# A change to a kernel

A Trainium2 kernel in Tile. Each change is traced through the code before it is run; then its result is given, and at the end why.

## The inputs

From the reference program:

~~~python
D_MODEL = 1024
BATCH = 1
SEQ = 128
DEPTH = 2
DEC_BATCH = 1
DEC_SEQ = 512
PAST_LEN = 128
GRID_W = 64
D_MIX = D_MODEL
M_HEADS = 4
M_DK = 32
M_DV = 64
G_HEADS = 4
G_DK = 32
G_DV = 64
G_RANK = 16
G_TAU = 16.0
A_HEADS = 8
A_DNOPE = 64
A_DROPE = 32
A_DV = 64
A_DQ = 256
A_DC = 128
A_SCALE = (A_DNOPE + A_DROPE) ** -0.5
CHUNK = 64
Q_BLOCK = 128
ROPE_BASE = 10000.0
FFN_HIDDEN = ((8 * D_MODEL + 3 * 256 - 1) // (3 * 256)) * 256
ALPHA = (2 * DEPTH) ** 0.25
BETA = (8 * DEPTH) ** -0.25
IN_SPLITS = (M_HEADS * M_DK, M_HEADS * M_DK, M_HEADS * M_DV, M_HEADS * M_DV, 4 * M_HEADS,
             G_HEADS * G_DK, G_HEADS * G_DK, G_HEADS * G_DV, G_HEADS * G_DV, 2 * G_RANK,
             A_DQ, A_DC, A_DROPE)
IN_COLS = sum(IN_SPLITS)
kernel_name = 'hybrid_mlstm_gla_mla_diffusion_step'
~~~

## The kernel

This version passes the check below. Parts that the changes do not touch are left out, as marked.

~~~python
import numpy as np
import concourse.bass as bass
import concourse.tile as tile
from concourse import mybir
F32 = mybir.dt.float32
F32R = mybir.dt.float32r
U8 = mybir.dt.uint8
AF = mybir.ActivationFunctionType
ALU = mybir.AluOpType
AX = mybir.AxisListType
PSUM = bass.MemoryType.PSUM
DRAM = bass.MemoryType.DRAM
L = 2
D = 1024
NT = 5
FF = 2816
NM = FF // 128
# ... lines 18 to 24 stand in the diff
GO = (0, 256)
EXP_LN_SET = 6
def tcol(t):
    return (0, t * 128) if t < 2 else (1, (t - 2) * 128)
def build(nc, tc, I, O, dbg=None, layers=L, stop=None):
    V, S, P, T = nc.vector, nc.scalar, nc.gpsimd, nc.tensor
    def dma(out, in_):
        return nc.sync.dma_start(out=out, in_=in_)
    def pool(name, bufs=1, **kw):
        return tc.tile_pool(name=name, bufs=bufs, reuse_waits="tile", **kw)
    def act(out, in_, f, **kw):
        return S.activation(out=out, in_=in_, func=f, **kw)
    def tt(out, a, b, op, e=V):
        return e.tensor_tensor(out=out, in0=a, in1=b, op=op)
    def ts(out, a, s1, s2, o0, o1=None, e=V):
        if o1 is None:
            return e.tensor_scalar(out, a, s1, None, op0=o0)
        return e.tensor_scalar(out, a, s1, s2, op0=o0, op1=o1)
    def stt(out, a, s, b, o0, o1, e=V):
        return e.scalar_tensor_tensor(out=out, in0=a, scalar=s, in1=b, op0=o0, op1=o1)
    def mm(out, lhsT, rhs, start=True, stop=True):
        return T.matmul(out, lhsT, rhs, start=start, stop=stop)
    def mm3(out, a, b, start, stop):
        mm(out, a[0], b[0], start, False)
        mm(out, a[0], b[1], False, False)
        mm(out, a[1], b[0], False, stop)
    def show(name, ap):
        if dbg is not None:
            dbg(name, ap)
    def load_set(k):
        return S.add_instruction(mybir.InstLoadActFuncSet(name=nc.get_next_instruction_name(), act_func_set_id=k))
    ADD, SUB, MUL, MAX, MIN = ALU.add, ALU.subtract, ALU.mult, ALU.max, ALU.min
    from contextlib import ExitStack
    top = ExitStack()
# ... lines 59 to 73 stand in the diff
        r = raw()
        dma(r[:, :n] if len(src.shape) == 2 else
            r[:, :n].rearrange("p (a b) -> p a b", a=src.shape[1]), src)
        h = wp.tile([128, 1024], F32R, tag="wh", bufs=SPL, name="wh")
        l = wp.tile([128, 1024], F32R, tag="wl", bufs=SPL, name="wl")
        act(h[:, :n], r[:, :n], AF.Copy)
        tt(l[:, :n], r[:, :n], h[:, :n].bitcast(F32), SUB)
# ... lines 81 to 87 stand in the diff
    lvm = cst.tile([128, 5, 32], U8, name="lvm")
    lvf = raw("lvf")[:, :160].rearrange("p (a b) -> p a b", a=5)
    dma(lvf, I["c_lvm"])
    V.tensor_copy(lvm, lvf)
    dg2 = cst.tile([128, 32], F32, name="dg2")
    dma(dg2, I["c_dg2"])
# ... lines 94 to 107 left out
    act(scT[:, :, 0:2], cT, AF.Silu)
    tc.keep_in_program_order(load_set(EXP_LN_SET))
    grow = dram.tile([L, 2, 2, 1024], F32, name="grow")
    xsp = dram.tile([NT, 128, 1024], F32, name="xsp")
    modT = {}
    def ada(l, grp):
# ... lines 114 to 120 stand in the diff
                r = raw()
                dma(r, I["w_ada"][l, k * 128:(k + 1) * 128, grp * 2048 + hf * 1024: grp * 2048 + (hf + 1) * 1024])
                rs.append(r)
# ... lines 124 to 138 stand in the diff
        parts = {0: ((0, 0), (1, 2)), 1: ((2, 2),), 2: ((3, 0),)}[grp]
        for part, j0 in parts:
            V.tensor_copy(mt[:, part].rearrange("p (j b) c -> p b j c", j=2), trv[:, :, j0:j0 + 2, 0:2])
        if grp:
# ... lines 143 to 148 stand in the diff
        A = cst.tile([128, 8, 2], F32, tag="affA", bufs=2, name="affA")
        B = cst.tile([128, 8, 2], F32, tag="affB", bufs=2, name="affB")
        sh, sc = mt[:, 2 * which], mt[:, 2 * which + 1]
        ts(A, sc, 1.0, None, ADD)
        if ln is None:
            V.tensor_copy(B, sh)
        else:
            g = cst.tile([128, 2, 8], F32, tag="lnfm", bufs=2, name="lnfm")
            dma(g, I["ln_fm"][ln[0], :, 2 * ln[1]:2 * ln[1] + 2, :])
            gg = g[:, 0].unsqueeze(2).to_broadcast([128, 8, 2])
# ... lines 159 to 163 left out
    def hT_tiles():
        return [(hp.tile([128, 8, GN[g]], F32R, tag=f"h{g}", name=f"h{g}"),
                 hp.tile([128, 8, GN[g]], F32R, tag=f"l{g}", name=f"l{g}")) for g in range(2)]
    def to_hT(z, t, AB, hT, tmp_pool):
        g, o = tcol(t)
        c = 0 if t == 0 else 1
        A, B = AB
        for hf in range(2):
            tr = pb("hTt")
            for j in range(4):
                k = hf * 4 + j
                T.transpose(tr[:, j * 128:(j + 1) * 128], z[:, k * 128:(k + 1) * 128], ident)
# ... lines 176 to 182 stand in the diff
    def rstd_small(out, a, tp, eps, n):
        pr = a.shape[0]
        ae = tp.tile([128, n], F32, tag=f"rs_a{n}", bufs=2, name="rs_a")[:pr]
        y = tp.tile([128, n], F32, tag=f"rs_y{n}", bufs=2, name="rs_y")[:pr]
        t1 = tp.tile([128, n], F32, tag=f"rs_t{n}", bufs=2, name="rs_t")[:pr]
        ts(ae, a, eps, None, ADD)
        act(y, ae, AF.Ln)
        act(y, y, AF.Exp, scale=-0.5)
        tt(t1, y, y, MUL)
        stt(t1, t1, -0.5, ae, MUL, MUL)
        stt(out, t1, 1.5, y, ADD, MUL)
# ... lines 194 to 205 stand in the diff
        kg = pp.tile([128, 640], F32, name="kg")
        gv = pp.tile([128, NT, 256], F32, name="gv")
        gn = pp.tile([128, 512], F32, name="gn")
        dma(gn, I["gn"][l:l + 1, :].to_broadcast([128, 512]))
        b2 = pp.tile([128, 256], F32, name="b2")
        dma(b2, I["g_b2"][l:l + 1, :].to_broadcast([128, 256]))
# ... lines 212 to 218 stand in the diff
            for g in range(2):
                acc = pa("acc")
                h, lo = hT[g]
# ... lines 222 to 238 stand in the diff
        km = mp.tile([128, 640], F32, name="km")
        v1 = mp.tile([128, NT, 4, 65], F32, name="v1")
        P.memset(v1[:, :, :, 64:65], 1.0)
# ... lines 242 to 251 stand in the diff
        F_, I_ = row("rowF"), row("rowI")
        P.memset(F_, 0.0)
        P.memset(I_, 0.0)
        gb = mp.tile([64, 2], F32, name="gbias")
        dma(gb, I["gbias"][l])
        fl = lambda a: a.rearrange("p a b -> p (a b)")
        for dst, src, r in ((I_, 96, 0), (F_, 100, 0), (I_, 104, 32), (F_, 108, 32)):
# ... lines 259 to 264 left out
        act(e_, e_, AF.Ln, bias=1.0)
# ... lines 266 to 280 left out
        mo = mp.tile([64, NT], F32, name="mo")
# ... lines 282 to 309 left out
        for i, (src, sc) in enumerate(((I_, -1.0), (e_, KSC), (eg, 1.0))):
            tr = pb("tokT")
# ... lines 312 to 333 left out
        for t in range(NT):
            tr = pb("kT")
# ... lines 336 to 358 left out
        mouts = {}
        ssq = pp.tile([128, NT, 2, 4], F32, name="ssq")
        for t in range(NT):
# ... lines 362 to 374 left out
            for p in range(2):
                sq = pq("qk")
# ... lines 377 to 396 left out
            tt(hs, hr[:, 0, :, 0:64], hr[:, 1, :, 0:64], ADD)
            mean = mp.tile([128, 4], F32, tag="mean", bufs=2, name="mean")
            V.tensor_reduce(mean, hs, AX.X, ADD)
            ts(mean, mean, -1.0 / 64, None, MUL)
            hc = mouts[t] = pp.tile([128, 4, 64], F32, tag="hc", bufs=NT, name="hc")
            tt(hc, hs, mean.unsqueeze(2).to_broadcast([128, 4, 64]), ADD)
# ... lines 403 to 412 stand in the diff
        Stt = {}
        for d in range(2):
            for j in range(1, 5):
                Stt[d, j] = gp.tile([128, 256], F32, name=f"S{d}{j}")
                if j == 1:
# ... lines 418 to 424 stand in the diff
            z = pb("z")
            mm(z[:, :256], misc[64:96, c], gw2[64:96, :])
            zb = gp.tile([128, 256], F32, tag="zb", bufs=2, name="zb")
            ze = gp.tile([128, 256], F32, tag="ze", bufs=2, name="ze")
            tt(zb, z[:, :256], b2, ADD)
            stt(ze, zb, -1.0, zb, MUL, MIN)
            act(ze, ze, AF.Exp)
            act(ze, ze, AF.Ln, bias=1.0)
            stt(zb, zb, 0.0, ze, MIN, SUB)
            lgh = gp.tile([128, 256], F32R, tag="lgh", bufs=2, name="lgh")
            lgl = gp.tile([128, 256], F32R, tag="lgl", bufs=2, name="lgl")
# ... lines 436 to 442 stand in the diff
                    mm(ep[:, :384], lgh[:, d * 128:(d + 1) * 128], w, True, False)
                    mm(ep[:, :384], lgl[:, d * 128:(d + 1) * 128], w, False, True)
                    act(Ed[:, 3 * s3:3 * s3 + 3], ep[:, :384].rearrange("p (a b) -> p a b", a=3), AF.Exp, scale=1.0 / 16)
                E.append(Ed)
            qh[t] = gp.tile([128, 2, 128], F32, tag="qh", bufs=NT, name="qh")
            kh[t] = gp.tile([128, 2, 128], F32, tag="kh", bufs=NT, name="kh")
            kx = gp.tile([128, 2, 128], F32, tag="kx", bufs=1, name="kx")
            for d in range(2):
                tt(kx[:, d], kg[:, c], E[d][:, 8], MUL)
                tt(qh[t][:, d], qg[:, c], E[d][:, 7], MUL)
            V.tensor_copy(totd[:, t, 0:1], E[0][:, 7, 127:128])
            V.tensor_copy(totd[:, t, 1:2], E[1][:, 7, 0:1])
            tr = pb("khT")
# ... lines 456 to 463 stand in the diff
                k_, q_ = kg[:, c], qg[:, c]
                tt(v(Xk[:, i], 0), v(E[0][:, i], 0), v(k_, 0), MUL, e=P)
                tt(v(Xk[:, i], 1), v(E[1][:, i], 1), v(k_, 1), MUL, e=P)
                tt(v(Xq[:, i], 1), v(E[0][:, i], 1), v(q_, 1), MUL)
                tt(v(Xq[:, i], 0), v(E[1][:, i], 0), v(q_, 0), MUL)
            A = At[t] = gp.tile([128, 4, 128], F32, tag="At", bufs=NT, name="At")
            for p in range(2):
# ... lines 471 to 488 left out
                tt(ac, lv[:, :, 256:288], dg2.unsqueeze(1).to_broadcast([128, 2, 32]), MUL)
                for i in range(5):
                    V.copy_predicated(ac, lvm[:, i].unsqueeze(1).to_broadcast([128, 2, 32]),
                                      lv[:, :, 96 + 32 * i:128 + 32 * i])
                for b in range(4):
                    o = slice(32 * b, 32 * b + 32)
# ... lines 495 to 500 stand in the diff
                t = pos2tile(d, j)
                U = pb("U2")
                mm(U[:, :256], kh[t][:, d], gv[:, t])
                for h in range(4):
                    r = slice(32 * h, 32 * h + 32)
                    cc = slice(64 * h, 64 * h + 64)
                    if j == 0:
                        V.tensor_copy(Sout[r, d], U[r, cc])
                    else:
# ... lines 510 to 526 stand in the diff
            if t:
                for d in range(2):
                    j = t if d == 0 else 5 - t
# ... lines 530 to 622 stand in the diff
        tt(krt, misc[32:64, 128:640], cs[32:64, 1], MUL)
        tt(kr[:, 256:768], kr[:, 256:768], krt, ADD)
        wuq = [wsplit(I["w_uq"][l, k]) for k in range(2)]
        def q_tile(m, evac):
            for g in range(2):
                acc = pa("qacc")
                c = slice(GO[g], GO[g] + GN[g])
                w = slice(m * 128, (m + 1) * 128)
                for k in range(2):
                    mm3(acc[:, :GN[g]], (wuq[k][0][:, w], wuq[k][1][:, w]), (cq[0][:, k, c], cq[1][:, k, c]), k == 0, k == 1)
# ... lines 633 to 639 stand in the diff
            tt(b[:, 128:640], b[:, 128:640], cs[:, 1], MUL)
            tt(a[:, 128:640], a[:, 128:640], b[:, 128:640], ADD)
        wkv = wsplit(I["w_ukv"][l])
        for kt in range(6):
            acc = pa("vacc")
# ... lines 645 to 651 stand in the diff
            Qh = [ap.tile([96, 640], F32, tag="Qh", bufs=3, name="Qh") for _ in range(2)]
            Kh = [ap.tile([96, 768], F32, tag="Kh", bufs=3, name="Kh") for _ in range(2)]
            def evq(acc, c):
                act(Qh[0][0:64, c], acc[0:64, :], AF.Copy, scale=ASC)
                act(Qh[1][0:64, c], acc[64:128, :], AF.Copy, scale=ASC)
            q_tile(p, evq)
            w = slice(p * 128, (p + 1) * 128)
            for cc in range(2):
                acc = pa("kacc")
# ... lines 661 to 668 left out
            Ps = {}
            for hh in range(2):
                h = 2 * p + hh
                for t in range(1, NT):
                    sp = pq("sp")
                    for cc in range(2):
# ... lines 675 to 681 stand in the diff
            sp = pb("spp")
            for hh in range(2):
                mm(sp[:, hh * 128:(hh + 1) * 128], Qh[hh][:, 0:128], Kh[hh][:, 0:128])
            nm = ap.tile([128, 2], F32, tag="nm2", bufs=2, name="nm2")
            V.tensor_reduce(nm, sp[:, 0:256].rearrange("p (a b) -> p a b", a=2), AX.X, MAX, negate=True)
            Pp = ap.tile([128, 256], F32, tag="Pp", bufs=2, name="Pp")
# ... lines 688 to 709 stand in the diff
            PTp = ap.tile([128, 256], F32, tag="PTp", bufs=2, name="PTp")
            V.tensor_copy(PTp, tr[:, 0:256])
            Op = pb("Op")
            for hh in range(2):
                h = 2 * p + hh
# ... lines 715 to 728 stand in the diff
            show(f"att{p}", on)
            for g in range(2):
                mh, ml = mixT[g]
                hsplit(mh[:, 4 + p], ml[:, 4 + p], on[:, GO[g]:GO[g] + GN[g]])
# ... lines 733 to 742 stand in the diff
            wh, wl = wsplit(src, 512 * len(ks))
            if ui >= tail:
                held.append((wh, wl, ks))
                continue
            for i, k in enumerate(ks):
                c = slice(512 * i, 512 * i + 512)
                for t in range(NT):
                    mm3(tl[t], lhs(k, t), (wh[:, c], wl[:, c]), k == 0, False)
        for t in range(NT):
            for wh, wl, ks in held:
                for i, k in enumerate(ks):
                    c = slice(512 * i, 512 * i + 512)
                    mm3(tl[t], lhs(k, t), (wh[:, c], wl[:, c]), k == 0, k == nk - 1)
            evac(tl[t], t)
    def norm_rows(fp, x, t, st):
        mv = fp.tile([128, 2], F32, tag="mv", bufs=2, name="mv")
# ... lines 759 to 767 stand in the diff
            dma(x[t], xsrc(t))
        def bcast_rows(n):
            gt = fp.tile([128, 2, 1024], F32, tag="grow", bufs=1, name="grow")
            for c in range(2):
                dma(gt[:, c], grow[l, n, c:c + 1].to_broadcast([128, 1024]))
            lw = fp.tile([128, 2, 1024], F32, tag="lrow", bufs=1, name="lrow")
# ... lines 774 to 776 left out
        def evac_to_x(gt, hf, first, stats):
            def f(acc, t):
                c = slice(hf * 512, hf * 512 + 512)
                tmp = fp.tile([128, 512], F32, tag="etmp", bufs=2, name="etmp")
                tt(tmp, acc, gt[:, 0 if t == 0 else 1, c], MUL)
                if first:
                    stt(x[t][:, c], x[t][:, c], ALPHA, tmp, MUL, ADD)
                else:
                    tt(x[t][:, c], x[t][:, c], tmp, ADD)
                if stats is not None:
                    V.bn_stats(stats[t][:, hf], x[t][:, c])
            return f
        gt, lw = bcast_rows(0)
        st = [fp.tile([128, 2, 6], F32, tag="st", bufs=NT, name="st") for t in range(NT)]
# ... lines 791 to 793 left out
        AB = affine(l, 1, (l, 0))
        hh = None
        for hf in range(2):
            units = [(I["w_out"][l, hf, u], (2 * u, 2 * u + 1)) for u in range(4)]
            b_form(units, lhs_mix, 8, evac_to_x(gt, hf, True, st))
        hh = hT_tiles()
# ... lines 800 to 806 left out
        gt, lw = bcast_rows(1)
        st = [fp.tile([128, 2, 6], F32, tag="st", bufs=NT, name="st") for t in range(NT)]
        m0 = 0
        for ci, nm_ in enumerate(CHUNKS):
            gT = {}
            for m in range(m0, m0 + nm_):
                wg = wsplit(I["w_gate"][l, m])
                wu = wsplit(I["w_up"][l, m])
# ... lines 815 to 833 stand in the diff
                return gT[m0 + k][0][:, t * 128:(t + 1) * 128], gT[m0 + k][1][:, t * 128:(t + 1) * 128]
            last = ci == len(CHUNKS) - 1
            for hf in range(2):
                units = []
                for u in range(0, nm_, 2):
                    ks = tuple(range(u, min(u + 2, nm_)))
# ... lines 840 to 843 left out
        if l + 1 < layers:
            AB = affine(l + 1, 0, (l, 1))
            hn = hT_tiles()
        for t in range(NT):
            norm_rows(fp, x[t], t, st[t])
# ... lines 849 to 882 stand in the diff
    W = np.zeros((128, 2, NSEG, 128), np.float32)
    tau = np.arange(128)[:, None]
    t = np.arange(128)[None, :]
    for i, h in enumerate(LEVELS):
# ... lines 887 to 895 left out
def _consts():
# ... lines 897 to 903 left out
    for lo, col in ((0, 0), (32, 127)):
# ... lines 905 to 917 left out
    for ax, pv in enumerate((pos // 64, pos % 64)):
        ang = pv.astype(f)[None, :] * inv[:, None]
        cc, ss = np.cos(ang).astype(f), np.sin(ang).astype(f)
# ... lines 921 to 924 left out
def layout(x):
# ... lines 926 to 933 left out
    mq, mk, mv, mo, mg, gq, gk, gv, gg, ga, acq, ackv, akr = np.split(w, sp, axis=2)
    sw = np.concatenate([np.arange(8, 16), np.arange(0, 8), np.arange(24, 32), np.arange(16, 24)])
    def mt(a):
        return a.reshape(L, 8, 128, a.shape[2]).transpose(0, 2, 1, 3).reshape(L, 128, -1)
    o["w_inA"] = np.stack([mt(a) for a in (acq[..., :128], acq[..., 128:], ackv, mq, mk, gq, gk)], 1)
    o["w_inM"] = mt(np.concatenate([akr, akr[..., sw], ga, mg], 2))
# ... lines 940 to 946 stand in the diff
    gb[:, 32:36, 0], gb[:, 32:36, 1] = b[:, 8:12], b[:, 12:16]
    o["gbias"] = gb
    o["gn"] = np.concatenate([x["m_norm_g"], x["g_norm_g"]], 1)
    w2 = np.zeros((L, 32, 256), f)
# ... lines 951 to 982 left out
OUTS = [("yp", (128, D)), ("ys", (512, D)), ("C", (L, 2, 4, 32, 64)), ("n", (L, 2, 4, 32)), ("m", (L, 2, 4)),
# ... lines 984 to 987 left out
def program(nc, arrays, **kw):
    I = {k: nc.dram_tensor(k, v.shape, mybir.dt.from_np(v.dtype), kind="ExternalInput").ap() for k, v in arrays.items()}
    O = {k: nc.dram_tensor("o_" + k, s, F32, kind="ExternalOutput").ap() for k, s in OUTS}
# ... lines 991 to 1003 left out
~~~

## The check

Each version is built for the chip and then run in the instruction-level simulator with its race detector on. The run must end, and the outputs must be finite and agree with the reference within bounds. A version can fail by a data race, a semaphore race, a deadlock, NaN or inf, wrong values, a read of memory that it has not written, or a refusal by the build. The simulator fills memory that was never written with NaN and refuses most reads of bytes that still belong to an earlier tile. Tile gives a tile its slot at its first write; tiles of one tag take their slots in the order in which the code first writes them, while other ready work may be reordered; a deadlock over slots is found when the kernel is built.

## Change 1, to the kernel above

~~~diff
--- before.py
+++ after.py
@@ -18,7 +18,7 @@
 ALPHA = (2 * L) ** 0.25
 KSC = 32 ** -0.5
 ASC = 96 ** -0.5
-CHUNKS = (8, 7, 7)
+CHUNKS = (11, 11)
 LEVELS = (64, 32, 16, 8, 4, 2, 1)
 NSEG = len(LEVELS) + 2
 GN = (256, 384)
@@ -59,15 +59,26 @@
     cst = top.enter_context(pool("cst"))
     wp = top.enter_context(pool("wp"))
     dram = top.enter_context(tc.tile_pool(name="dram", bufs=1, space=DRAM))
-    ps = top.enter_context(tc.tile_pool(name="ps", bufs=1, space=PSUM))
     hp = top.enter_context(pool("hp"))
+    ring = {}
+    def psum(name, **tags):
+        st = ExitStack()
+        p = st.enter_context(tc.tile_pool(name=name, bufs=1, space=PSUM, reuse_waits="tile"))
+        ring.clear()
+        for t, (n, w) in tags.items():
+            ring[t] = (p, n, w)
+        assert sum(n * w for n, w in tags.values()) <= 8
+        return st
+    def pt(t, name):
+        p, n, w = ring[t]
+        return p.tile([128, 512] if w == 1 else [128, w, 512], F32, tag=t, bufs=n, name=name)
     def pa(name="pa"):
-        return ps.tile([128, 512], F32, tag="a", bufs=2, name=name)
+        return pt("a", name)
     def pb(name="pb"):
-        return ps.tile([128, 512], F32, tag="b", bufs=2, name=name)
+        return pt("b", name)
     def pq(name="pq"):
-        return ps.tile([128, 2, 512], F32, tag="q", bufs=2, name=name)
-    RAW, SPL = 6, 4
+        return pt("q", name)
+    RAW, SPL = 4, 3
     def raw(name="raw"):
         return wp.tile([128, 1024], F32, tag="raw", bufs=RAW, name=name)
     def wsplit(src, n=1024):
@@ -81,7 +92,7 @@
         return h, l
     ident = cst.tile([128, 128], F32, name="ident")
     dma(ident, I["c_ident"])
-    ones = cst.tile([128, 128], F32, name="ones")
+    ones = cst.tile([128, 1], F32, name="ones")
     V.memset(ones, 1.0)
     maskT = cst.tile([128, 2, 128], F32, name="maskT")
     dma(maskT, I["c_mask"])
@@ -114,7 +125,7 @@
         if l not in modT:
             modT[l] = cst.tile([128, 4, 8, 2], F32, name=f"modT{l}")
         mt = modT[l]
-        acc = pa("ada")
+        acc = pt("c", "ada")
         for k in range(8):
             rs = []
             for hf in range(2):
@@ -124,15 +135,15 @@
             for j in range(4):
                 mm(acc[32 * j:32 * j + 32, :], scT[:, k, :], rs[j // 2][:, (j % 2) * 512:(j % 2) * 512 + 512],
                    k == 0, k == 7)
+            if k < 7:
+                yield
         bias = raw("adab")[:, :512]
         for j in range(4):
             dma(bias[32 * j:32 * j + 32, :],
-                I["b_ada"][l:l + 1, grp * 2048 + j * 512: grp * 2048 + (j + 1) * 512].partition_broadcast(32)
-                if False else
                 I["b_ada"][l:l + 1, grp * 2048 + j * 512: grp * 2048 + (j + 1) * 512].to_broadcast([32, 512]))
         rows = raw("adar")[:, :512]
         tt(rows, acc, bias, ADD)
-        tr = pb("adaT")
+        tr = pt("c", "adaT")
         for b in range(4):
             T.transpose(tr[:, b * 128:(b + 1) * 128], rows[:, b * 128:(b + 1) * 128], ident)
         trv = tr.rearrange("p (b j c) -> p b j c", b=4, j=4)
@@ -143,6 +154,7 @@
             j0 = 0 if grp == 1 else 2
             for j in range(2):
                 dma(grow[l, grp - 1, :, j * 512:(j + 1) * 512], rows[32 * (j0 + j):32 * (j0 + j) + 2, :])
+        yield
     lngb = {}
     def affine(l, which, ln):
         mt = modT[l]
@@ -176,7 +188,10 @@
             tmp = tmp_pool.tile([128, 4, 128], F32, tag="hTtmp", bufs=2, name="hTtmp")
             for j in range(4):
                 k = hf * 4 + j
-                ts(tmp[:, j], tr[:, j * 128:(j + 1) * 128], A[:, k, c:c + 1], B[:, k, c:c + 1], MUL, ADD)
+                if j % 2:
+                    act(tmp[:, j], tr[:, j * 128:(j + 1) * 128], AF.Identity, scale=A[:, k, c:c + 1], bias=B[:, k, c:c + 1])
+                else:
+                    ts(tmp[:, j], tr[:, j * 128:(j + 1) * 128], A[:, k, c:c + 1], B[:, k, c:c + 1], MUL, ADD)
             h, l = hT[g]
             act(h[:, hf * 4:hf * 4 + 4, o:o + 128], tmp, AF.Copy)
             tt(l[:, hf * 4:hf * 4 + 4, o:o + 128], tmp, h[:, hf * 4:hf * 4 + 4, o:o + 128].bitcast(F32), SUB)
@@ -194,12 +209,15 @@
     def hsplit(h, l, src):
         act(h, src, AF.Copy)
         tt(l, src, h.bitcast(F32), SUB)
-    def mixer(l, hT):
+    def mixer(l, hT, adas, pm0):
+        pm = pm0 if l == 0 else psum(f"ps_m{l}", q=(1, 2), a=(2, 1), b=(4, 1))
         lat = ExitStack()
         pr = lat.enter_context(pool(f"lat{l}", side="right"))
         acq = [pr.tile([128, 640], F32, name=f"acq{i}") for i in range(2)]
         akv = pr.tile([128, 640], F32, name="akv")
         misc = pr.tile([112, 640], F32, name="misc")
+        cq = (pr.tile([128, 2, 640], F32R, name="cqh"), pr.tile([128, 2, 640], F32R, name="cql"))
+        ckv = (pr.tile([128, 768], F32R, name="ckvh"), pr.tile([128, 768], F32R, name="ckvl"))
         persist = ExitStack()
         pp = persist.enter_context(pool(f"persist{l}"))
         qg = pp.tile([128, 640], F32, name="qg")
@@ -212,7 +230,11 @@
         gw2 = pp.tile([96, 256], F32, name="gw2")
         dma(gw2[64:96, :], I["g_w2"][l])
         ksc = pp.tile([128, 8], F32, name="ksc")
-        def a_tile(src, M, evac, n=1024):
+        def weave(n):
+            for _ in range(n):
+                next(adas, None)
+        def a_tile(src, M, evac, n=1024, wv=0):
+            weave(wv)
             wh, wl = wsplit(src, n)
             wh = wh[:, :n].rearrange("p (k m) -> p k m", k=8)
             wl = wl[:, :n].rearrange("p (k m) -> p k m", k=8)
@@ -222,17 +244,20 @@
                 for k in range(8):
                     mm3(acc[:M, :GN[g]], (wh[:, k], wl[:, k]), (h[:, k], lo[:, k]), k == 0, k == 7)
                 evac(acc[:M, :GN[g]], slice(GO[g], GO[g] + GN[g]))
-        def b_half(hf, evac):
-            ws = [wsplit(I["w_inB"][l, hf, u]) for u in range(4)]
+        def b_quarter(q, evac, wv=0):
+            ws = []
+            for u in range(2):
+                weave(wv)
+                ws.append(wsplit(I["w_inB"][l, q, u]))
             for t in range(NT):
                 g, o = tcol(t)
                 h, lo = hT[g]
                 acc = pa("accB")
                 for k in range(8):
-                    wh, wl = ws[k // 2]
-                    c = slice((k % 2) * 512, (k % 2) * 512 + 512)
-                    mm3(acc, (h[:, k, o:o + 128], lo[:, k, o:o + 128]), (wh[:, c], wl[:, c]), k == 0, k == 7)
-                evac(acc, t)
+                    wh, wl = ws[k // 4]
+                    c = slice((k % 4) * 256, (k % 4) * 256 + 256)
+                    mm3(acc[:, :256], (h[:, k, o:o + 128], lo[:, k, o:o + 128]), (wh[:, c], wl[:, c]), k == 0, k == 7)
+                evac(acc[:, :256], t)
         m1 = ExitStack()
         mp = m1.enter_context(pool(f"ml{l}"))
         qm = mp.tile([128, 640], F32, name="qm")
@@ -242,10 +267,7 @@
         a_tile(I["w_inM"][l], 112, lambda a, c: act(misc[:, c], a, AF.Copy), n=8 * 112)
         a_tile(I["w_inA"][l, 3], 128, lambda a, c: act(qm[:, c], a, AF.Copy))
         a_tile(I["w_inA"][l, 4], 128, lambda a, c: act(km[:, c], a, AF.Copy))
-        def ev0(acc, t):
-            act(v1[:, t, :, 0:64], acc[:, 0:256].rearrange("p (h v) -> p h v", h=4), AF.Copy)
-            V.tensor_copy(gv[:, t, :], acc[:, 256:512])
-        b_half(0, ev0)
+        b_quarter(0, lambda acc, t: act(v1[:, t, :, 0:64], acc.rearrange("p (h v) -> p h v", h=4), AF.Copy))
         R = [64, NT, 128]
         def row(name):
             return mp.tile(R, F32, name=name)
@@ -403,10 +425,11 @@
             act(hs, hc, AF.Square)
             V.tensor_reduce(ssq[:, t, 0], hs, AX.X, ADD)
         m1.close()
+        b_quarter(1, lambda acc, t: act(gv[:, t, :], acc, AF.Copy), wv=4)
         def evs(dst, sc=1.0):
             return lambda a, c: act(dst[:, c], a, AF.Copy, scale=sc)
-        a_tile(I["w_inA"][l, 5], 128, evs(qg, KSC))
-        a_tile(I["w_inA"][l, 6], 128, evs(kg))
+        a_tile(I["w_inA"][l, 5], 128, evs(qg, KSC), wv=4)
+        a_tile(I["w_inA"][l, 6], 128, evs(kg), wv=4)
         g1 = ExitStack()
         gp = g1.enter_context(pool(f"gla{l}"))
         At, qh, kh = {}, {}, {}
@@ -418,7 +441,6 @@
                     dma(Stt[d, j], I["sinit"][l, d])
                 else:
                     P.memset(Stt[d, j], 0.0)
-        gate = gp.tile([128, NT, 512], F32, name="gate")
         totd = gp.tile([128, NT, 2], F32, name="totd")
         for t in (0, 1, 4, 2, 3):
             c = slice(t * 128, (t + 1) * 128)
@@ -436,7 +458,7 @@
             hsplit(lgh, lgl, zb)
             E = []
             for d in range(2):
-                Ed = gp.tile([128, NSEG, 128], F32, tag=f"E{d}", bufs=1, name=f"E{d}")
+                Ed = gp.tile([128, NSEG, 128], F32, tag=f"E{d}", bufs=2, name=f"E{d}")
                 for s3 in range(3):
                     ep = pb("ep")
                     w = wseg[:, d, s3 * 384:(s3 + 1) * 384]
@@ -456,8 +478,8 @@
             for d in range(2):
                 T.transpose(tr[:, d * 128:(d + 1) * 128], kx[:, d], ident)
             act(kh[t], tr[:, :256].rearrange("p (d x) -> p d x", d=2), AF.Copy)
-            Xk = gp.tile([128, 7, 128], F32, tag="Xk", bufs=1, name="Xk")
-            Xq = gp.tile([128, 7, 128], F32, tag="Xq", bufs=1, name="Xq")
+            Xk = gp.tile([128, 7, 128], F32, tag="Xk", bufs=2, name="Xk")
+            Xq = gp.tile([128, 7, 128], F32, tag="Xq", bufs=2, name="Xq")
             for i, hw in enumerate(LEVELS):
                 def v(a, half):
                     return a.rearrange("p (n s h) -> p n s h", s=2, h=hw)[:, :, half]
@@ -495,6 +517,49 @@
                     ob = slice(32 * (b ^ 1), 32 * (b ^ 1) + 32)
                     act(A[o, hs2, ob], lv[o, :, 64:96], AF.Copy)
                     P.tensor_copy(A[o, hs2, o], ac[o])
+        a_tile(I["w_inA"][l, 0], 128, evs(acq[0]), wv=4)
+        a_tile(I["w_inA"][l, 1], 128, evs(acq[1]), wv=4)
+        a_tile(I["w_inA"][l, 2], 128, evs(akv), wv=4)
+        agn = pr.tile([128, 3], F32, name="agn")
+        dma(agn, I["agn"][l])
+        def sqt(src):
+            a = pr.tile([128, 640], F32, tag="sq2", bufs=1, name="sq2")
+            act(a, src, AF.Square)
+            return a
+        ssp = pa("ssp")
+        for i, (srcs, off) in enumerate(((acq, 0), ([akv], 5))):
+            sq = [sqt(a) for a in srcs]
+            for t in range(NT):
+                for j, a in enumerate(sq):
+                    mm(ssp[:, off + t:off + t + 1], a[:, t * 128:(t + 1) * 128], ones[:, 0:1], j == 0, j == len(sq) - 1)
+        ra_ = pr.tile([128, 10], F32, name="ra_")
+        ts(ra_[:, 0:5], ssp[:, 0:5], 1.0 / 256, None, MUL)
+        ts(ra_[:, 5:10], ssp[:, 5:10], 1.0 / 128, None, MUL)
+        rr = pr.tile([128, 10], F32, name="rr")
+        rstd_small(rr, ra_, pr, 1e-6, 10)
+        def scaled(dst, src, g, cc):
+            for t0, n in ((0, 4), (4, 1)):
+                R_ = pa("Rb")
+                for i in range(n):
+                    T.transpose(R_[:, i * 128:(i + 1) * 128],
+                                rr[:, cc + t0 + i:cc + t0 + i + 1].to_broadcast([128, 128]), ident)
+                c = slice(t0 * 128, (t0 + n) * 128)
+                stt(dst[:, c], src[:, c], g, R_[:, :n * 128], MUL, MUL)
+        for i in range(2):
+            scaled(acq[i], acq[i], agn[:, i:i + 1], 0)
+            hsplit(cq[0][:, i], cq[1][:, i], acq[i])
+        scaled(akv, akv, agn[:, 2:3], 5)
+        nc_ = pr.tile([128, 128], F32, name="nc_")
+        dma(nc_, I["ckvT"][l])
+        for dst, src in ((slice(0, 128), akv[:, 0:128]), (slice(128, 256), nc_), (slice(256, 768), akv[:, 128:640])):
+            hsplit(ckv[0][:, dst], ckv[1][:, dst], src)
+        tr = pa("ckT")
+        T.transpose(tr[:, 0:128], akv[:, 0:128], ident)
+        T.transpose(tr[:, 128:160], misc[0:32, 0:128], ident[0:32, 0:32])
+        cko = pr.tile([128, 160], F32, name="cko")
+        V.tensor_copy(cko, tr[:, 0:160])
+        dma(O["ckv"][l], cko[:, 0:128])
+        dma(O["kr"][l], cko[:, 128:160])
         Sout = gp.tile([128, 2, 64], F32, name="Sout")
         for j in range(0, 4):
             for d in range(2):
@@ -510,17 +575,6 @@
                         stt(Stt[d, j + 1][r, cc], Stt[d, j][r, cc], totd[r, t, d:d + 1], U[r, cc], MUL, ADD)
                 if j == 0:
                     dma(O["S"][l, d].rearrange("h d v -> (h d) v"), Sout[:, d])
-        def ev1(acc, t):
-            gt = gate[:, t]
-            e = gp.tile([128, 512], F32, tag="sge", bufs=2, name="sge")
-            act(e, acc, AF.Exp, scale=-1.0)
-            ts(e, e, 1.0, None, ADD)
-            V.reciprocal(gt, e)
-            tt(gt[:, 256:512], acc[:, 256:512], gt[:, 256:512], MUL)
-            tt(gt, gt, gn, MUL, e=P)
-        b_half(1, ev1)
-        mixT = hT_tiles()
-        show("gate", gate)
         gos = {}
         for t in range(NT):
             o = pb("go")
@@ -530,93 +584,58 @@
                     mm(o[:, :256], qh[t][:, d], Stt[d, j], d == 0, False)
             for h in range(4):
                 mm(o[:, 64 * h:64 * h + 64], At[t][:, h], gv[:, t, 64 * h:64 * h + 64], not t, not t or h == 3)
-            go = gos[t] = gp.tile([128, 4, 64], F32, tag="go", bufs=3, name="go")
+            go = gos[t] = gp.tile([128, 4, 64], F32, tag="go", bufs=NT, name="go")
             V.tensor_copy(go, o[:, :256].rearrange("p (h v) -> p h v", h=4))
-            sqr = gp.tile([128, 4, 64], F32, tag="sqr", bufs=2, name="sqr")
+            sqr = gp.tile([128, 4, 64], F32, tag="sqr", bufs=1, name="sqr")
             act(sqr, go, AF.Square)
             V.tensor_reduce(ssq[:, t, 1], sqr, AX.X, ADD)
             rs = gp.tile([128, 8], F32, tag="rs8", bufs=2, name="rs8")
             a8 = gp.tile([128, 8], F32, tag="a8", bufs=2, name="a8")
             ts(a8, ssq[:, t].rearrange("p a b -> p (a b)"), 1.0 / 64, None, MUL)
             rstd_small(rs, a8, gp, 1e-6, 8)
-            mx = gp.tile([128, 2, 4, 64], F32, tag="mx", bufs=2, name="mx")
-            tt(mx[:, 0], mouts[t], rs[:, 0:4].unsqueeze(2).to_broadcast([128, 4, 64]), MUL)
-            tt(mx[:, 1], go, rs[:, 4:8].unsqueeze(2).to_broadcast([128, 4, 64]), MUL)
-            mxf = mx.rearrange("p a h v -> p (a h v)")
-            tt(mxf, mxf, gate[:, t], MUL, e=P)
-            show(f"mix{t}", mxf)
+            for i, src in enumerate((mouts[t], go)):
+                tt(src, src, rs[:, 4 * i:4 * i + 4].unsqueeze(2).to_broadcast([128, 4, 64]), MUL)
+                tt(src, src, gn[:, i * 256:(i + 1) * 256].rearrange("p (h v) -> p h v", h=4), MUL, e=P)
+        mixs = {}
+        def evg(q):
+            def f(acc, t):
+                e = gp.tile([128, 256], F32, tag="sge", bufs=2, name="sge")
+                act(e, acc, AF.Exp, scale=-1.0)
+                ts(e, e, 1.0, None, ADD)
+                V.reciprocal(e, e)
+                if q:
+                    tt(e, acc, e, MUL)
+                src = (mouts[t], gos[t])[q].rearrange("p h v -> p (h v)")
+                tt(src, src, e, MUL)
+                show(f"mix{q}{t}", src)
+                mixs[q, t] = src
+            return f
+        b_quarter(2, evg(0), wv=4)
+        b_quarter(3, evg(1), wv=4)
+        weave(100)
+        mixT = hT_tiles()
+        for t in range(NT):
             tr = pb("mxT")
             for k in range(4):
-                T.transpose(tr[:, k * 128:(k + 1) * 128], mxf[:, k * 128:(k + 1) * 128], ident)
+                T.transpose(tr[:, k * 128:(k + 1) * 128], mixs[k // 2, t][:, (k % 2) * 128:(k % 2) * 128 + 128], ident)
             g, of = tcol(t)
             mh, ml = mixT[g]
             act(mh[:, 0:4, of:of + 128], tr.rearrange("p (k x) -> p k x", k=4), AF.Copy)
             tt(ml[:, 0:4, of:of + 128], tr.rearrange("p (k x) -> p k x", k=4),
                mh[:, 0:4, of:of + 128].bitcast(F32), SUB)
-        a_tile(I["w_inA"][l, 0], 128, evs(acq[0]))
-        a_tile(I["w_inA"][l, 1], 128, evs(acq[1]))
-        a_tile(I["w_inA"][l, 2], 128, evs(akv))
         g1.close()
         persist.close()
+        pm.close()
+        pm = psum(f"ps_a{l}", q=(2, 2), a=(1, 1), b=(2, 1), o=(1, 1))
         at = ExitStack()
         ap = at.enter_context(pool(f"att{l}"))
-        cq = (ap.tile([128, 2, 640], F32R, name="cqh"), ap.tile([128, 2, 640], F32R, name="cql"))
-        ckv = (ap.tile([128, 768], F32R, name="ckvh"), ap.tile([128, 768], F32R, name="ckvl"))
-        kr = ap.tile([32, 768], F32, name="kr")
         qr = [ap.tile([128, 640], F32, name=f"qr{r}") for r in range(2)]
         Vt = ap.tile([128, 6, 512], F32, name="Vt")
         sums = ap.tile([128, NT, 8], F32, name="sums")
-        lr = ExitStack()
-        gp = lr.enter_context(pool(f"lr{l}"))
-        agn = gp.tile([128, 3], F32, name="agn")
-        dma(agn, I["agn"][l])
-        sq2 = [gp.tile([128, 640], F32, tag="sq2", bufs=2, name="sq2") for _ in range(2)]
-        act(sq2[0], acq[0], AF.Square)
-        act(sq2[1], acq[1], AF.Square)
-        ssp = pb("ssp")
-        for t in range(NT):
-            c = slice(t * 128, (t + 1) * 128)
-            mm(ssp[:, t:t + 1], sq2[0][:, c], ones[:, 0:1], True, False)
-            mm(ssp[:, t:t + 1], sq2[1][:, c], ones[:, 0:1], False, True)
-        sq3 = gp.tile([128, 640], F32, tag="sq2", bufs=2, name="sq3")
-        act(sq3, akv, AF.Square)
-        for t in range(NT):
-            c = slice(t * 128, (t + 1) * 128)
-            mm(ssp[:, 5 + t:6 + t], sq3[:, c], ones[:, 0:1])
-        ra_ = gp.tile([128, 10], F32, name="ra_")
-        ts(ra_[:, 0:5], ssp[:, 0:5], 1.0 / 256, None, MUL)
-        ts(ra_[:, 5:10], ssp[:, 5:10], 1.0 / 128, None, MUL)
-        rr = gp.tile([128, 10], F32, name="rr")
-        rstd_small(rr, ra_, gp, 1e-6, 10)
-        Rq = pq("Rq")
-        Rk = pq("Rk")
-        for t in range(NT):
-            for Rx, cc in ((Rq, t), (Rk, 5 + t)):
-                dst = Rx[:, 0, t * 128:(t + 1) * 128] if t < 4 else Rx[:, 1, 0:128]
-                T.transpose(dst, rr[:, cc:cc + 1].to_broadcast([128, 128]), ident)
-        nq = gp.tile([128, 640], F32, name="nq")
-        for src, Rx, gi, (dh, dl) in ((acq[0], Rq, 0, (cq[0][:, 0], cq[1][:, 0])),
-                                      (acq[1], Rq, 1, (cq[0][:, 1], cq[1][:, 1]))):
-            stt(nq[:, 0:512], src[:, 0:512], agn[:, gi:gi + 1], Rx[:, 0, :], MUL, MUL)
-            stt(nq[:, 512:640], src[:, 512:640], agn[:, gi:gi + 1], Rx[:, 1, 0:128], MUL, MUL)
-            hsplit(dh, dl, nq)
-        nk = gp.tile([128, 768], F32, name="nk")
-        dma(nk[:, 128:256], I["ckvT"][l])
-        stt(nk[:, 0:128], akv[:, 0:128], agn[:, 2:3], Rk[:, 0, 0:128], MUL, MUL)
-        stt(nk[:, 256:640], akv[:, 128:512], agn[:, 2:3], Rk[:, 0, 128:512], MUL, MUL)
-        stt(nk[:, 640:768], akv[:, 512:640], agn[:, 2:3], Rk[:, 1, 0:128], MUL, MUL)
-        hsplit(ckv[0], ckv[1], nk)
-        tr = pb("ckT")
-        T.transpose(tr[:, 0:128], nk[:, 0:128], ident)
-        T.transpose(tr[:, 128:160], misc[0:32, 0:128], ident[0:32, 0:32])
-        cko = gp.tile([128, 160], F32, name="cko")
-        V.tensor_copy(cko, tr[:, 0:160])
-        dma(O["ckv"][l], cko[:, 0:128])
-        dma(O["kr"][l], cko[:, 128:160])
-        cs = gp.tile([128, 2, 512], F32, name="cs")
+        kr = ap.tile([32, 768], F32, name="kr")
+        cs = ap.tile([128, 2, 512], F32, name="cs")
         dma(cs, I["c_rope"])
-        kr = pr.tile([32, 768], F32, name="kr")
-        krt = gp.tile([32, 512], F32, name="krt")
+        krt = pr.tile([128, 640], F32, tag="sq2", bufs=1, name="krt")[0:32, 0:512]
         V.tensor_copy(kr[:, 0:128], misc[0:32, 0:128])
         dma(kr[:, 128:256], I["krT"][l])
         tt(kr[:, 256:768], misc[0:32, 128:640], cs[0:32, 0], MUL)
@@ -633,7 +652,7 @@
                 evac(acc[:, :GN[g]], c)
         for r in range(2):
             a = qr[r]
-            b = gp.tile([128, 640], F32, tag="qsw", bufs=1, name="qsw")
+            b = pr.tile([128, 640], F32, tag="sq2", bufs=1, name="qsw")
             q_tile(4 + r, evs(a, ASC))
             q_tile(6 + r, evs(b, ASC))
             tt(a[:, 128:640], a[:, 128:640], cs[:, 0], MUL)
@@ -645,7 +664,6 @@
             c = slice(kt * 128, (kt + 1) * 128)
             mm3(acc, (ckv[0][:, c], ckv[1][:, c]), (wkv[0][:, 512:1024], wkv[1][:, 512:1024]), True, True)
             act(Vt[:, kt], acc, AF.Copy)
-        lr.close()
         am = ExitStack()
         ap = am.enter_context(pool(f"am{l}"))
         for p in range(4):
@@ -675,7 +693,7 @@
                         mm(sp[:, cc, 0:320], Qh[hh][:, t * 128:(t + 1) * 128], Kh[hh][:, 128 + cc * 320:448 + cc * 320])
                     nm = ap.tile([128, 1], F32, tag="nm", bufs=4, name="nm")
                     V.tensor_reduce(nm, sp[:, :, 0:320], AX.XY, MAX, negate=True)
-                    Pt = ap.tile([128, 640], F32, tag="Pt", bufs=9, name="Pt")
+                    Pt = ap.tile([128, 640], F32, tag="Pt", bufs=10, name="Pt")
                     act(Pt.rearrange("p (a b) -> p a b", a=2), sp[:, :, 0:320], AF.Exp, bias=nm,
                         accum_out=sums[:, t, h:h + 1])
                     Ps[hh, t] = Pt
@@ -688,22 +706,23 @@
             for hh in range(2):
                 act(Pp[:, hh * 128:(hh + 1) * 128], sp[:, hh * 128:(hh + 1) * 128], AF.Exp, bias=nm[:, hh:hh + 1],
                     accum_out=sums[:, 0, 2 * p + hh:2 * p + hh + 1])
-            O_ = pa("O")
+            O_ = pt("o", "O")
+            def ptile(hh, kt):
+                tr = pb("PT")
+                for t in range(1, NT):
+                    T.transpose(tr[:, (t - 1) * 128:t * 128], Ps[hh, t][:, kt * 128:(kt + 1) * 128], ident)
+                PT = ap.tile([128, 512], F32, tag="PT", bufs=8, name="PT")
+                if kt % 2:
+                    V.tensor_copy(PT, tr)
+                else:
+                    act(PT, tr, AF.Copy)
+                return PT
+            PA = [ptile(0, kt) for kt in range(NT)]
             for kt in range(NT):
-                PTs = []
-                for hh in range(2):
-                    tr = pb("PT")
-                    for t in range(1, NT):
-                        T.transpose(tr[:, (t - 1) * 128:t * 128], Ps[hh, t][:, kt * 128:(kt + 1) * 128], ident)
-                    PT = ap.tile([128, 512], F32, tag="PT", bufs=4, name="PT")
-                    if hh:
-                        V.tensor_copy(PT, tr)
-                    else:
-                        act(PT, tr, AF.Copy)
-                    PTs.append(PT)
+                PB = ptile(1, kt)
                 for hh in range(2):
                     h = 2 * p + hh
-                    mm(O_[64 * hh:64 * hh + 64, :], Vt[:, 1 + kt, h * 64:(h + 1) * 64], PTs[hh], kt == 0, kt == NT - 1)
+                    mm(O_[64 * hh:64 * hh + 64, :], Vt[:, 1 + kt, h * 64:(h + 1) * 64], (PA[kt], PB)[hh], kt == 0, kt == NT - 1)
             tr = pb("PTp")
             for hh in range(2):
                 T.transpose(tr[:, hh * 128:(hh + 1) * 128], Pp[:, hh * 128:(hh + 1) * 128], ident)
@@ -715,14 +734,14 @@
                 mm(Op[64 * hh:64 * hh + 64, 0:128], Vt[:, 0, h * 64:(h + 1) * 64], PTp[:, hh * 128:(hh + 1) * 128])
             rec = ap.tile([128, NT, 2], F32, tag="rec", bufs=2, name="rec")
             V.reciprocal(rec, sums[:, :, 2 * p:2 * p + 2])
-            Rr = pq("Rr")
-            for t in range(NT):
-                dst = Rr[:, 0, t * 128:(t + 1) * 128] if t < 4 else Rr[:, 1, 0:128]
-                for hh in range(2):
-                    mm(dst[64 * hh:64 * hh + 64], rec[:, t, hh:hh + 1].to_broadcast([128, 64]), ident)
             Rs = ap.tile([128, 640], F32, tag="Rs", bufs=1, name="Rs")
-            act(Rs[:, 0:512], Rr[:, 0, :], AF.Copy)
-            act(Rs[:, 512:640], Rr[:, 1, 0:128], AF.Copy)
+            for t0, n in ((0, 4), (4, 1)):
+                Rr = pb("Rr")
+                for i in range(n):
+                    for hh in range(2):
+                        mm(Rr[64 * hh:64 * hh + 64, i * 128:(i + 1) * 128],
+                           rec[:, t0 + i, hh:hh + 1].to_broadcast([128, 64]), ident)
+                act(Rs[:, t0 * 128:(t0 + n) * 128], Rr[:, :n * 128], AF.Copy)
             on = ap.tile([128, 640], F32, tag="on", bufs=1, name="on")
             tt(on[:, 0:128], Op[:, 0:128], Rs[:, 0:128], MUL)
             tt(on[:, 128:640], O_, Rs[:, 128:640], MUL)
@@ -733,10 +752,10 @@
         am.close()
         at.close()
         lat.close()
+        pm.close()
         return mixT
     def b_form(units, lhs, nk, evac):
-        q1 = pq("accq")
-        tl = [pa("accd"), pa("accd"), q1[:, 0], q1[:, 1], pb("accd")]
+        tl = [pa("accd") for _ in range(NT)]
         tail = len(units) - 2
         held = []
         for ui, (src, ks) in enumerate(units):
@@ -759,9 +778,11 @@
         V.bn_aggr(mv, st)
         rs = fp.tile([128, 1], F32, tag="lrs", bufs=2, name="lrs")
         rstd_small(rs, mv[:, 1:2], fp, 1e-5, 1)
-        ts(x, x, mv[:, 0:1], rs, SUB, MUL)
+        nb = fp.tile([128, 1], F32, tag="lnb", bufs=2, name="lnb")
+        stt(nb, mv[:, 0:1], -1.0, rs, MUL, MUL)
+        act(x, x, AF.Identity, scale=rs, bias=nb)
     def tail_half(l, mixT, xsrc):
-        fs = ExitStack()
+        fs = psum(f"ps_f{l}", a=(6, 1), b=(2, 1))
         fp = fs.enter_context(pool(f"ffn{l}"))
         x = [fp.tile([128, 1024], F32, name=f"x{t}") for t in range(NT)]
         for t in range(NT):
@@ -815,19 +836,22 @@
                 gh = fp.tile([128, 640], F32R, tag="gh", bufs=max(CHUNKS) + 1, name="gh")
                 gl = fp.tile([128, 640], F32R, tag="gl", bufs=max(CHUNKS) + 1, name="gl")
                 gT[m] = (gh, gl)
+                def gu(acc, w, g):
+                    for k in range(8):
+                        c = slice(k * 128, (k + 1) * 128)
+                        mm3(acc[:, :GN[g]], (w[0][:, c], w[1][:, c]), (hh[g][0][:, k], hh[g][1][:, k]), k == 0, k == 7)
+                sgs = []
+                for g in range(2):
+                    pg = pa("pg")
+                    gu(pg, wg, g)
+                    sg = fp.tile([128, 384], F32, tag="sg", bufs=4, name="sg")
+                    act(sg[:, :GN[g]], pg[:, :GN[g]], AF.Silu)
+                    sgs.append(sg)
                 for g in range(2):
                     n = GN[g]
-                    pg = pa("pg")
-                    pu = pb("pu") if m % 2 else None
-                    if pu is None:
-                        pqt = pq("pu")
-                        pu = pqt[:, 0]
-                    for acc, w in ((pg, wg), (pu, wu)):
-                        for k in range(8):
-                            c = slice(k * 128, (k + 1) * 128)
-                            mm3(acc[:, :n], (w[0][:, c], w[1][:, c]), (hh[g][0][:, k], hh[g][1][:, k]), k == 0, k == 7)
-                    sg = fp.tile([128, 384], F32, tag="sg", bufs=2, name="sg")
-                    act(sg[:, :n], pg[:, :n], AF.Silu)
+                    pu = pa("pu")
+                    gu(pu, wu, g)
+                    sg = sgs[g]
                     tt(sg[:, :n], sg[:, :n], pu[:, :n], MUL)
                     hsplit(gh[:, GO[g]:GO[g] + n], gl[:, GO[g]:GO[g] + n], sg[:, :n])
             def lhs_g(k, t):
@@ -849,34 +873,44 @@
             if l + 1 < layers:
                 to_hT(x[t], t, AB, hn, fp)
         for t in range(NT):
-            e = P if l + 1 < layers else V
-            tt(x[t], x[t], lw[:, 0], MUL, e=e)
-            tt(x[t], x[t], lw[:, 1], ADD, e=e)
+            end = l + 1 == layers
+            tt(x[t], x[t], lw[:, 0], MUL, e=V if end and t > 2 else P)
+            tt(x[t], x[t], lw[:, 1], ADD, e=V if end and t > 3 else P)
             if l + 1 < layers:
                 dma(xsp[t], x[t])
             else:
                 dma(O["yp"] if t == 0 else O["ys"][(t - 1) * 128:t * 128, :], x[t])
         fs.close()
         return hn if l + 1 < layers else None
-    ada(0, 0)
+    def xin(t):
+        return I["xp"] if t == 0 else I["xs"][(t - 1) * 128:t * 128, :]
+    pm = psum("ps_m0", q=(1, 2), a=(2, 1), c=(1, 1), b=(3, 1))
+    for _ in ada(0, 0):
+        pass
     AB = affine(0, 0, None)
     hT = hT_tiles()
     sp0 = ExitStack()
     p0 = sp0.enter_context(pool("p0"))
-    def xin(t):
-        return I["xp"] if t == 0 else I["xs"][(t - 1) * 128:t * 128, :]
+    xT = p0.tile([128, 8, 640], F32, name="xT")
     for t in range(NT):
-        r = raw()
+        r = p0.tile([128, 1024], F32, tag="xrow", bufs=3, name="xrow")
         dma(r, xin(t))
-        to_hT(r, t, AB, hT, p0)
+        for hf in range(2):
+            tr = pb("hTt")
+            for j in range(4):
+                k = hf * 4 + j
+                T.transpose(tr[:, j * 128:(j + 1) * 128], r[:, k * 128:(k + 1) * 128], ident)
+            trv = tr.rearrange("p (j x) -> p j x", j=4)
+            act(xT[:, 4 * hf:4 * hf + 4, t * 128:(t + 1) * 128], trv, AF.Copy)
+    for k in range(8):
+        for c, cs in ((0, slice(0, 128)), (1, slice(128, 640))):
+            ts(xT[:, k, cs], xT[:, k, cs], AB[0][:, k, c:c + 1], AB[1][:, k, c:c + 1], MUL, ADD)
+        for g in range(2):
+            hsplit(hT[g][0][:, k], hT[g][1][:, k], xT[:, k, GO[g]:GO[g] + GN[g]])
     sp0.close()
-    ada(0, 1)
-    ada(0, 2)
+    adas = (None for a in ((0, 1), (0, 2)) + tuple((1, i) for i in range(3 if layers > 1 else 0)) for _ in ada(*a))
     for l in range(layers):
-        mixT = mixer(l, hT)
-        if l + 1 < layers:
-            for grp in range(3):
-                ada(l + 1, grp)
+        mixT = mixer(l, hT, adas if l == 0 else iter(()), pm if l == 0 else None)
         hT = tail_half(l, mixT, xin if l == 0 else (lambda t: xsp[t]))
     top.close()
 def _wseg():
@@ -940,7 +974,8 @@
     def halves(a):
         n = a.shape[1] // 256
         return a.reshape(L, n, 2, 128, 2, 512).transpose(0, 4, 1, 3, 2, 5).reshape(L, 2, n, 128, 1024)
-    o["w_inB"] = halves(np.concatenate([mv, gv, mo, gg], 2))
+    o["w_inB"] = np.stack([a.reshape(L, 2, 4, 128, 256).transpose(0, 1, 3, 2, 4).reshape(L, 2, 128, 1024)
+                           for a in (mv, gv, mo, gg)], 1)
     gb = np.zeros((L, 64, 2), f)
     b = x["m_gate_b"]
     gb[:, 0:4, 0], gb[:, 0:4, 1] = b[:, 0:4], b[:, 4:8]
~~~

### Trace

1. Hunks in diff order.
 - `CHUNKS = (11, 11)`: sizes `gh`/`gl` at 12 slots.
 - `psum(...)`/`ring`/`pt`: phase-scoped PSUM pools. `RAW, SPL = 4, 3`.
 - `ones` becomes `[128, 1]`.
 - `ada` becomes a generator on tag `c`, with a yield after each k and one at the end.
 - `to_hT`: odd j go to ScalarE.
 - `mixer`: takes `adas`, `pm0`; `cq`, `ckv` move to `pr`.
 - `weave`, `a_tile(wv)`, `b_quarter` replace `b_half`; `w_inB` is repacked.
 - GLA: `E`, `Xk`, `Xq` get 2 slots; `gate` is removed.
 - Latent block moves into the GLA phase, with `sqt` on tag `sq2`, `bufs=1`.
 - Gating is applied through `evg`; `mixs` feeds the transposes.
 - Attention: pool `ps_a`, `krt`/`qsw` on `sq2`, `Pt` 10 slots, `PT` 8, `O_` on `o`, `Rr` on `b`.
 - `b_form`: five `pa` tiles. `norm_rows` ends in an `act`.
 - FFN: gate for both groups, then up; `sg` has 4 slots.
 - Start-up: `xT` path, lazy `adas`.

2. PSUM bank counts. `ps_m0`: q 1×2 + a 2 + c 1 + b 3 = 8. `ps_m1`: 2+2+4 = 8. `ps_a`: 4+1+2+1 = 8. `ps_f`: 6+2 = 8. The Trainium skill gives eight 2 KiB banks per partition, so each phase fits.

3. Does `ada` ask for tag `c` after `ps_m0` closes? Groups (0,1),(0,2),(1,0),(1,1),(1,2) give 5×8 = 40 yields. Weaves by hand: `b_quarter(1)` 2×4 = 8; `qg`, `kg` 8; `acq`×2, `akv` 12; quarters 2 and 3, 16. That is 44, and `weave(100)` follows before `pm.close()`. All is drained in layer 0. Layer 1 gets `iter(())`. Within `ada`, `tr` takes the one `c` slot after `tt(rows, acc, bias, ADD)`, the last read of `acc`. Closed.

4. `w_inB` packing. Each of mv, gv, mo, gg is (L,1024,256), reshaped to (L,2,4,128,256), transposed to (L,2,128,4,256), flattened to (L,2,128,1024). Quarter q, unit u, k = 4u+i sits at columns 256i. The kernel reads `ws[k // 4]` at `(k % 4) * 256`: k=0 gives unit 0 column 0, k=5 gives unit 1 column 256, k=7 gives unit 1 column 768. It matches.

5. Weight slots with `SPL` 3. `wuq` holds 2 and `wkv` holds 1 through the head loop, which calls no further split. `b_form` with 11 k's has 6 units, the last with one k; it holds 2 plus one in flight. `wg`, `wu` need 2. Closed.

6. The latent block. `acq` has two entries, so the first trip is `srcs = acq`:
 `a = pr.tile([128, 640], F32, tag="sq2", bufs=1, name="sq2")`
 `sq = [sqt(a) for a in srcs]`
 Call one: tile s0, first written by `act(a, src, AF.Square)` from `acq[0]`. Call two: tile s1, same tag, written from `acq[1]`. Both are kept in the list `sq`. Is s0 dead before s1's first write?

7. Its readers are in the loop after the list is complete:
 `mm(ssp[:, off + t:off + t + 1], a[:, t * 128:(t + 1) * 128], ones[:, 0:1], j == 0, j == len(sq) - 1)`
 t=0: mm(s0, start), mm(s1, stop). t=1: mm(s0, start), mm(s1, stop). Middle t=2 is the same. Last t=4: mm(s0), mm(s1). So s0's last reader is the ninth matmul, while s1's first reader is the second.
 The tag has one slot. The write of s1 waits for the release of s0. That release waits for the t=4 read of s0. That matmul stands behind the t=0 read of s1 on TensorE, which waits for the write of s1. The cycle is closed.

8. Could reordering of ready work break it? It would have to move all five s0 matmuls ahead of every s1 matmul. They write one tile, `ssp`, in one bank. The Trainium skill says `first_mm` clears the written bits of the whole 2 KiB bank on the quadrants touched. Moving the t=1 start before the t=0 stop would therefore destroy column 0's pending accumulation, and Tile gives two TensorE instructions on one bank of a tile queue order, which keeps them as written. The removed code used `bufs=2` for the two live squares, and its third square came only after their reads. Nothing printed gives `sq2` a second slot in `pr`. The suspicion stands: a slot cycle.

9. Trip two, `[akv]`, is one tile with five reads and would be sound. `krt` and `qsw` share the tag: `krt`'s last read, `tt(kr[:, 256:768], kr[:, 256:768], krt, ADD)`, precedes the first `qsw` write, and each `qsw` is read before the next. Only the first trip is faulty.

10. `ssp` itself: columns 0–4 and 5–9 are closed groups in sequence, so a later bank clear harms nothing. It is read by the two `ts` calls before `pa("Rb")` wants its slot. `ones[:, 0:1]` fits the shrunk tile.

11. Engines: `tt(src, src, gn..., MUL, e=P)` uses SBUF operands only. The `evg` reads of `acc` in PSUM are on ScalarE and VectorE, with one PSUM tensor input each. `mouts` lives in `pp` and `gos` has NT slots, so both survive until `mxT`. Legal.

12. Attention slots. `PA` holds 5 `PT` slots, `PB` adds one at a time, 8 available. `Pt` needs 2×4 = 8 of 10. `Op` stays live over two `Rr` tiles with `b` at 2; the first `Rr` is released by its `act` before the second needs a slot, and a free-slot allocator can give that one back. Whether one does here matters only later than step 7.

13. Space. Attention changes as follows: `wp` −16384, `ones` −508, `lat` about +20.5 KB, `att` −16384 (`cq`, `ckv`) +4096 (`cs`), `am` +2560+8192, and the old second `kr` in `pr` −3072. The net is slightly negative. GLA grows by about 5 KB (`lat` +20.5 KB, `wp` −16.4 KB, `E`/`X` +16.4 KB, `gate`/`mx`/`sge`/`sqr` −17.4 KB, `go` +2 KB). Constant and mask tiles are in left-out lines, so its total cannot be formed; a refusal for space is possible but not shown.

14. FFN: `b_form` wants five `a` tiles of six, and `pg`/`pu` are each read before reuse. `sg` needs 2 of 4 slots, with the silu values kept in SBUF until the `pu` multiply. `nb = -mean*rs` and `act(x, scale=rs, bias=nb)` equals (x−mean)·rs. Start-up `xT` applies column 0 to 0:128 and column 1 to 128:640, as `c` did before. Closed.

15. Weighing. The `sq2` cycle in steps 6–8 holds on every schedule and is present in layer 0; slot cycles are found at build. A space refusal in the GLA phase is the only rival, and it rests on unseen sizes. The forecast is a deadlock over the single `sq2` slot.

Verdict before the run: it deadlocks (chance of passing: 4 in 100).

### Result

The version deadlocked.

~~~text
DeadlockException: Deadlock detected!
Tile sq2_3093 (needed by I-3094, InstActivation from kernel.py::36) is waiting for a slot of tag 'sq2' (without tag= or offset=, a tile's tag is its name) of pool 'lat0' (bufs=1); all of that tag's slots are held by sq2_3091.
Tile affA_13482 (needed by I-13484, InstTensorScalarPtr from kernel.py::41) is waiting for a slot of tag 'affA' (without tag= or offset=, a tile's tag is its name) of pool 'cst' (bufs=2); all of that tag's slots are held by affA_4891, affA_9080.
Tile wh_3657 (needed by I-3659, InstActivation from kernel.py::36) is waiting for a slot of tag 'wh' (without tag= or offset=, a tile's tag is its name) of pool 'wp' (bufs=3); all of that tag's slots are held by wh_3409, wh_3448, wh_3651.
Tile raw_4904 (needed by I-4905, InstDMACopy from kernel.py::32) is waiting for a slot of tag 'raw' (without tag= or offset=, a tile's tag is its name) of pool 'wp' (bufs=4); all of that tag's slots are held by raw_3655, raw_3877, raw_3883, raw_3961.
If the tiles on a line above must be live at the same time, raise bufs= for their tag or give some of them another tag.
  line 1034, in kernel: program(nc, arrays)
  line 1027, in program: with tile.TileContext(nc) as tc:
~~~

## Trying a fix

Steps 6 to 8 found it: `sq2_3093` is the second square, and `sq2_3091`, the first, holds the only slot of `sq2` in `lat0`. The squares need two slots. Tag `Xk` of `gp` has two, larger, unused after the GLA loop, so `pr` need not grow.

~~~diff
--- before.py
+++ after.py
@@ -524,5 +524,5 @@
         dma(agn, I["agn"][l])
         def sqt(src):
-            a = pr.tile([128, 640], F32, tag="sq2", bufs=1, name="sq2")
+            a = gp.tile([128, 640], F32, tag="Xk", bufs=2, name="sq2")
             act(a, src, AF.Square)
             return a
~~~

Both `acq` squares can be live at once, and the `akv` square waits only for reads already ahead of it on TensorE. A square needs 640 columns of the 896 in an `Xk` slot, so no pool grows; `krt` and `qsw` keep `sq2`. The waits on `wh`, `raw` and `affA` concern later tiles and should clear with it. What remains is a fault the deadlock hid: a value error in the reordered phases. Chance of passing: 84 in 100.

The patched version passed the check.

The run confirms that a second slot clears the deadlock; the patched version was not run on a chip. The patch cures the fault, since both `acq` squares now have storage while the matmuls read them. The squares now also wait for the last `Xk` tiles of the GLA loop to be released. `bufs=2` at all three printed uses of `sq2` is another place, at 2560 more bytes in `pr`; it was not tried.

## Why change 1 failed

The rule comes from the message: tiles of one tag that must be live at the same time need as many slots, or different tags. Before the change the two `acq` squares were protected by `bufs=2`, and the `akv` square was written after the code that read them. The change kept both squares live in a list but left their tag one slot.

On a chip. The build stops while the instructions are being ordered, so no program exists and nothing reaches a chip.

The trace in hindsight. The forecast was right, and steps 6 to 8 decided it.

Step 1 says that `ada` has "a yield after each k and one at the end". The lines `if k < 7:` and `yield` leave out the last k, so a group has seven yields in the loop and one at the end, the eight that step 3 counts.

Step 13 is off in the GLA sum: "`lat` +20.5 KB" leaves out the removed `kr = pr.tile([32, 768], ...)`, 3072 bytes, which the same step subtracts for attention. By the printed tiles `lat` grows 20428 − 3072 = 17356 bytes. With `ones` −508 the GLA phase grows 1488 bytes, not "about 5 KB". This takes a pool's printed tiles as its reservation, which is a guess.

Step 15 calls a space refusal in the GLA phase the only rival, but step 13 never counts the FFN phase. There `gh`/`gl` go from 9 to 12 slots (+15360), `sg` from 2 to 4 (+3072) and `lnb` adds 8, so after `wp` −16384 and `ones` −508 it grows 1548 bytes on the same reckoning.

The possible space refusal rested on left-out tiles. The patched version keeps these sizes and passed, so that doubt is settled. Step 12's doubt over `Rr` slots is settled too, since those lines stand there unchanged.

To carry over. When a tag gets more tiles than it has slots, the write of a new tile waits for the last reader of the tile whose slot it takes. If that reader must come after a reader of the new tile, the wait is a cycle: the tag needs another slot, one of the tiles another tag, or the reads another order. Make this count wherever tiles are kept for later reads, as in a list, and again when a change alters `bufs=` or the order of the reads.
